# A change to a kernel

A Trainium2 kernel in raw Bass. Each change is traced through the code before it is run; then its result is given, and at the end why.

## The inputs

From the reference program:

~~~python
D_MODEL = 1024
BATCH = 1
SEQ = 256
DEPTH = 1
CTX_LEN = 256
GRID_W = 64
EPS = 1e-6
ATT_HEADS = 8
ATT_KV_HEADS = 2
ATT_GROUP = ATT_HEADS // ATT_KV_HEADS
ATT_HEAD_DIM = 64
WINDOW = 128
ATT_BLOCK = 128
ROPE_BASE = 10000.0
ROPE_AXIS_DIM = ATT_HEAD_DIM // 2
ML_HEADS = 4
ML_V_DIM = 128
ML_QK_DIM = 64
ML_CHUNK = 64
ML_CONV = 3
ATT_WIDTH = ATT_HEADS * ATT_HEAD_DIM
ATT_KV_WIDTH = ATT_KV_HEADS * ATT_HEAD_DIM
ML_WIDTH = ML_HEADS * ML_V_DIM
ML_QK_WIDTH = ML_HEADS * ML_QK_DIM
ML_GATES = 4 * ML_HEADS
MIX_WIDTH = ATT_WIDTH + ML_WIDTH
FFN_HIDDEN = -(-8 * D_MODEL // (3 * 256)) * 256
COLS = (ATT_WIDTH, ATT_KV_WIDTH, ATT_KV_WIDTH, ML_QK_WIDTH, ML_QK_WIDTH, ML_WIDTH, ML_WIDTH, ML_GATES)
IN_WIDTH = sum(COLS)
SPLIT_AT = tuple(sum(COLS[:i + 1]) for i in range(len(COLS) - 1))
CHUNK = 64
N_META = 16
WINDOW_CHUNKS = WINDOW // CHUNK
GLA_HEADS = 4
GLA_DK = 64
GLA_DV = 128
GLA_GATE_RANK = 16
GLA_GATE_TEMP = 16.0
D_FF = 2816
GLA_QK = GLA_HEADS * GLA_DK
def setup_inputs(seed=0):
    out = dict(first_inputs(seed))
    for name, value in second_inputs(seed + 1).items():
        if name != "x":
            out[name + "_2"] = value
    return out
def setup_inputs(seed=0):
    import zlib
    import numpy as np
    out = dict(_drawn_inputs(seed))
    spreads = {}
    factors = {'attn_sink': 8.0,
     'g_mlstm_out': 3.269,
     'g_post_mix': 2.784,
     'g_post_ffn': 3.209,
     'ffn1_norm_2': 6.63,
     'mix_norm_2': 4.7,
     'gla_gate_b_2': 4.784,
     'gla_out_norm_2': 24.653,
     'att_sinks_2': 64.0,
     'ffn2_norm_2': 23.16}
    for name, (base, spread) in spreads.items():
        noise = np.random.default_rng([zlib.crc32(name.encode()), seed]).standard_normal(out[name].shape)
        drawn = base * np.exp(spread * noise) if base else spread * noise
        out[name] = __import__('jax').numpy.asarray(drawn.astype(out[name].dtype))
    for name, factor in factors.items():
        out[name] = (out[name] * factor).astype(out[name].dtype)
    return out
~~~

## The kernel

This version passes the check below. Parts that the changes do not touch are left out, as marked.

~~~python
from contextlib import ExitStack
import numpy as np
import concourse.bass as bass
from concourse import mybir
F32 = mybir.dt.float32
F32R = mybir.dt.float32r
U32 = mybir.dt.uint32
ACT = mybir.ActivationFunctionType
ALU = mybir.AluOpType
ds = bass.ds
P = 128
D = 1024
KD = D // P
T = 256
L = 256
META = 16
TM = META + T
# ... lines 18 to 21 left out
HD = 64
NHEAD = 8
HALF = KH // 2
SLOT = HALF * P
RING = 4
QS = -(HD ** -0.5)
V_C, V_BADA, V_NORM, V_CONV, V_GML, V_GB, V_GO = 0, 16, 64, 128, 140, 144, 146
V_SINK1, V_SINK2, V_BG, NV = 147, 155, 163, 164
N_PRE, N_POST, N_PREF, N_POSTF, N_F1, N_MIX, N_F2, N_FIN = range(8)
PHASES = [("ada1", 4), ("win0", 1), ("win1", 1), ("win2", 1), ("win3", 1), ("win4", 1), ("ada2", 7), ("wout", 2), ("ada3", 1),
# ... lines 32 to 34 left out
COUNT = dict(PHASES)
BASE, USE = {}, {}
# ... lines 37 to 39 left out
    BASE[_name], USE[_name] = _its[_name in ADA], _use
# ... lines 41 to 46 left out
def ring_lead(g):
    name = [n for n, _ in PHASES if n not in ADA and BASE[n] <= g][-1]
    return RING_AT[name] - BASE[name]
def shape_constants():
# ... lines 51 to 79 left out
    first = [a.reshape(P, -1) for a in (perm, np.cos(ang), np.sin(ang), win, ordf, ordb, low, sel, one_row)]
# ... lines 81 to 93 left out
def program(nc, dr, out):
    with ExitStack() as root:
        def sbuf(stack, name, shape, dt=F32):
            return stack.enter_context(nc.sbuf_tensor(name, shape, dt))
        def sem(name):
            return root.enter_context(nc.semaphore(name))
# ... lines 100 to 106 left out
        R = sbuf(root, "R", [P, KD, TM])
# ... lines 108 to 112 left out
        inv = sbuf(root, "inv", [P, 512])
# ... lines 114 to 178 left out
        ffn = ExitStack()
        nH = sbuf(ffn, "nH", [P, KD, TM], F32R)
        nL = sbuf(ffn, "nL", [P, KD, TM], F32R)
# ... lines 182 to 187 stand in the diff
        hbuf = sbuf(ffn2, "hbuf", [P, 2, TM])
        ffn2.close()
        blk2 = ExitStack()
# ... lines 191 to 195 left out
        glT = sbuf(blk2, "glT", [16, TM])
        kvraw2 = sbuf(blk2, "kvraw2", [P, 2, TM])
        gkT = sbuf(blk2, "gkT", [P, 2, TM])
        gqT = sbuf(blk2, "gqT", [P, 2, T])
        gvT = sbuf(blk2, "gvT", [P, 4, TM])
        qT2 = sbuf(blk2, "qT2", [P, 4, T])
        grT = sbuf(blk2, "grT", [P, 4, T])
        gab = sbuf(blk2, "gab", [P, 2 * KD, T])
# ... lines 204 to 220 left out
        acc = root.enter_context(nc.psum_tensor("acc", [P, 4, 512], F32))
        wk = root.enter_context(nc.psum_tensor("wk", [P, 4, 512], F32))
        vec_in, tok_in, cst_in, c1_in, c2_in = (sem(n) for n in ("vec_in", "tok_in", "cst_in", "c1_in", "c2_in"))
        raw_ready = [sem(f"raw_ready{j}") for j in range(RING)]
        hi_ready, lo_ready = sem("hi_ready"), sem("lo_ready")
        mm_done = sem("mm_done")
        acc_free = [sem("acc_free0"), sem("acc_free1")]
        act_chain, dve_chain = sem("act_chain"), sem("dve_chain")
        silu_ready, mods_ready = sem("silu_ready"), sem("mods_ready")
        ada_done, ada_row, ada_cols, ada_used = sem("ada_done"), sem("ada_row"), sem("ada_cols"), sem("ada_used")
        sq5_sum = sem("sq5_sum")
        sq_ready, ssq_ps, rms_ready = sem("sq_ready"), sem("ssq_ps"), sem("rms_ready")
# ... lines 233 to 238 stand in the diff
        s_ps, s_max, p_exp, p_norm = sem("s_ps"), sem("s_max"), sem("p_exp"), sem("p_norm")
        pt_ps, pt_ready, o_ps, oh_ready, ol_ready = (sem(n) for n in ("pt_ps", "pt_ready", "o_ps", "oh_ready", "ol_ready"))
        gt_log, lf_ready, rows_ps, rows_ready = sem("gt_log"), sem("lf_ready"), sem("rows_ps"), sem("rows_ready")
        wk_arg, wk_ready = sem("wk_arg"), sem("wk_ready")
        rope_ps, rope_ready, avt_ps, avz_ready = sem("rope_ps"), sem("rope_ready"), sem("avt_ps"), sem("avz_ready")
        mvt_ps, vtok_ready, conv_ready, mqk_ready = sem("mvt_ps"), sem("vtok_ready"), sem("conv_ready"), sem("mqk_ready")
        kt_ps, ktok_ready, ks_ps, ks_ready = sem("kt_ps"), sem("ktok_ready"), sem("ks_ps"), sem("ks_ready")
        kw_ready, cst_ps, cst_ready = sem("kw_ready"), sem("cst_ps"), sem("cst_ready")
        ms_ps, mb_ps, mw_ready, z_ready, e_ready = (sem(n) for n in ("ms_ps", "mb_ps", "mw_ready", "z_ready", "e_ready"))
        a_ready, qw_ready, nd_ps, nd_used = sem("a_ready"), sem("qw_ready"), sem("nd_ps"), sem("nd_used")
        hsum_ready, hsq_ready, hss_ps, hrms = sem("hsum_ready"), sem("hsq_ready"), sem("hss_ps"), sem("hrms")
        mlo_ready, mlh_ready, mll_ready = sem("mlo_ready"), sem("mlh_ready"), sem("mll_ready")
        z_ps, z_abs, z_ln, b_ready, eb_ready = (sem(n) for n in ("z_ps", "z_abs", "z_ln", "b_ready", "eb_ready"))
        bl_ready, ed_ready, kd_ready, qk_ready = sem("bl_ready"), sem("ed_ready"), sem("kd_ready"), sem("qk_ready")
        gvt_ps, gvt_ready, kdt_ps, kdt_ready = sem("gvt_ps"), sem("gvt_ready"), sem("kdt_ps"), sem("kdt_ready")
        kv_ps, st_ready, at_ps, at_ready = sem("kv_ps"), sem("st_ready"), sem("at_ps"), sem("at_ready")
# ... lines 255 to 260 stand in the diff
        GV_BANKS = [wk[:, 2, :], wk[:, 3, :], acc[:, 2, :], acc[:, 3, :], wk[:, 2, :]]
        MV_BANKS = {2: wk[:, 0, :], 3: wk[:, 1, :], 0: wk[:, 2, :], 1: wk[:, 3, :]}
        CST_BANKS = [wk[:, 1, :], wk[:, 2, :], acc[:, 2, :], acc[:, 3, :]]
# ... lines 264 to 266 left out
        def chunk(c):
            return (0, META) if c == 0 else (META + 64 * (c - 1), META + 64 * c)
# ... lines 269 to 275 left out
        def _(sp):
# ... lines 277 to 296 left out
            def down(name, w):
                with sp.Fori(0, COUNT[name]) as i:
                    for j in range(4):
                        rows = w[SLOT * (j % 2):SLOT * (j % 2) + SLOT, ds(256 * i + P * (j // 2), P)]
                        load(name, i, j, rows.rearrange("(k p) m -> p k m", p=P))
            def gate_up(name, wg, wu, up0, behind_ada=False):
                def iteration(i):
                    for j in range(4):
                        load(name, i, j, panel(wg, 256 * i, j) if j < 2 else panel(wu, 256 * i + up0, j - 2))
                if behind_ada:
                    iteration(0)
                with sp.Fori(int(behind_ada), COUNT[name]) as i:
                    iteration(i)
# ... lines 310 to 349 left out
        def _(pool):
            pool.memset(cinq[:], 0.0)
# ... lines 352 to 358 stand in the diff
            pool.memset(avz2[:], 0.0)
            pool.memset(attm[:], 0.0).then_inc(zero2, 1)
# ... lines 361 to 366 left out
        def _(act):
# ... lines 368 to 373 left out
            def split(g, j, width, lead):
                act.wait_ge(raw_ready[j], 16 * (g + lead) + 16)
                if not (isinstance(g, int) and g == 0):
                    act.wait_ge(mm_done, 4 * g + j - 3)
                act.activation(hi[:, j, 0:width], raw[:, j, 0:width], ACT.Copy).then_inc(hi_ready, 1)
            def pipeline(name, width, evac, ahead, evac_first=False):
                first, n = BASE[name], COUNT[name]
                if n > 1:
                    with act.Fori(1, n) as i:
                        for j in range(4):
                            split(first + i, j, width, ring_lead(first))
                            evac(i - 1, j)
                for j in range(4):
                    if evac_first:
                        evac(n - 1, j)
                    if ahead:
                        split(first + n, j, ahead[j], ring_lead(first + n))
                    if not evac_first:
                        evac(n - 1, j)
            K4 = [1024] * 4
            DN = [SLOT] * 4
# ... lines 395 to 398 left out
            def multiplied(name, i, j):
                act.wait_ge(mm_done, 4 * (BASE[name] + i) + j + 1)
# ... lines 401 to 412 left out
            def norm_rms(n, width):
                act.wait_ge(ssq_ps, n + 1)
                act.activation(rms[:, 0:width], wk[:, 0, 0:width], ACT.Sqrt, bias=epsc,
                               scale=1.0 / D).then_inc(rms_ready, 1)
# ... lines 417 to 541 left out
            def square_r(k, width, t0, wait):
                act.wait_ge(*wait)
                act.activation(sq[:, k, 0:width], R[:, k, t0:t0 + width], ACT.Square).then_inc(sq_ready, 1)
            def gate_up(name, f, width, ahead):
                def evac(i, j):
                    if j == 1:
                        multiplied(name, i, j)
                        act.wait_ge(acc_free[1], USE[name] + i)
                        act.activation(sg[:, :, 0:width], acc[:, 0:2, 0:width], ACT.Silu).then_inc(acc_free[0], 1)
                    if j == 3:
                        act.wait_ge(acc_free[1], USE[name] + i + 1)
                        act.activation(gH[:, ds(2 * i, 2), 0:width], hbuf[:, :, 0:width], ACT.Copy).then_inc(gh_ready, 1)
                pipeline(name, 1024, evac, ahead)
            def normed(first, width, shift, weights=None):
                for k in range(KD):
                    if weights and k in (5, 7):
                        split(weights, (k - 1) // 2, 1024, ring_lead(weights))
                    act.wait_ge(xn_ready, first + k + 1)
                    if shift is None:
                        act.activation(nH[:, k, 0:width], sq[:, k, 0:width], ACT.Copy).then_inc(nh_ready, 1)
# ... lines 562 to 567 stand in the diff
            for k in range(KD):
                square_r(k, T, META, (r_ready, k + 1))
            for j in range(2):
                split(BASE["gu0"], j, 1024, ring_lead(BASE["gu0"]))
            norm_rms(2, T)
            ada_row2(7)
            normed(16, T, 24, BASE["gu0"])
            gate_up("gu0", 0, T, DN)
            load_sqrt(1)
# ... lines 577 to 586 stand in the diff
                        square_r(ds(2 * i + j // 2, 1), width, t0, (acc_free[j // 2], USE[name] + i + 1))
# ... lines 588 to 619 stand in the diff
            ins.then_inc(z_abs, 1)
            act.wait_ge(z_abs, 1)
            link(act.activation(tA[:], tA[:], ACT.Exp, scale=-1.0))
# ... lines 623 to 625 left out
            act.activation(avz2[0:META, 0, :, 64:128], acc[0:META, 0, 0:P].rearrange("p (g d) -> p g d", g=2), ACT.Copy)
            act.activation(avz2[:, 1:3, :, 64:128], acc[:, 0, P:3 * P].rearrange("p (t g d) -> p t g d", t=2, g=2),
                           ACT.Copy).then_inc(av2_ready, 1)
            act.wait_ge(ks2_ps, 1)
            act.activation(kS2[:], acc[:, 1, 0:TM], ACT.Copy).then_inc(ks2_ready, 1)
            for c in range(5):
                act.wait_ge(gvt_ps, c + 1)
                n = chunk(c)[1] - chunk(c)[0]
                act.activation(gvtok[0:n, c, :], GV_BANKS[c][0:n, :], ACT.Copy).then_inc(gvt_ready, 1)
            act.wait_ge(b_ready, 1)
            act.activation(tA[:], tC[:], ACT.Exp, scale=1.0 / 16)
            act.activation(tB[:], tC[:], ACT.Exp, scale=-1.0 / 16).then_inc(eb_ready, 1)
            act.wait_ge(bl_ready, 1)
            act.activation(tC[:, :, 0:208], tC[:, :, 0:208], ACT.Exp, scale=-1.0 / 16).then_inc(ed_ready, 1)
            for u in range(17):
# ... lines 641 to 644 left out
                if u >= 1:
                    n = u + 3
                    split(BASE["in2g"] + n // 4, n % 4, 1024, ring_lead(BASE["in2g"]))
                    b = UNITS[u - 1][1]
                    act.wait_ge(pt_ps, 16 + u)
                    act.activation(pT2[0:META, (u - 1) % 2, 0:P], wk[0:META, 2, 0:P], ACT.Copy)
                    act.activation(pT2[:, (u - 1) % 2, P:P * (b + 2)], wk[:, 2, P:P * (b + 2)],
# ... lines 652 to 669 stand in the diff
            grt = (tC, kdT)
            act.wait_ge(go_ps, 1)
            act.activation(og[:, 0:2, 0:T], acc[:, 0, :].rearrange("p (h t) -> p h t", h=2), ACT.Copy)
            act.activation(gsq[0][:, :, 0:T], acc[:, 0, :].rearrange("p (h t) -> p h t", h=2), ACT.Square).then_inc(go_ready, 1)
            act.wait_ge(go_ps, 2)
            act.activation(og[:, 2:4, 0:T], acc[:, 1, :].rearrange("p (h t) -> p h t", h=2), ACT.Copy).then_inc(go_cross, 1)
            act.wait_ge(go_sum, 1)
            act.activation(gsq[1][:, :, 0:T], og[:, 2:4, 0:T], ACT.Square).then_inc(go_ready, 1)
            for n in range(2):
                act.wait_ge(gss_ps, n + 1)
                act.activation(grt[n][:, :, 0:T], wk[:, 2 + n, :].rearrange("p (h t) -> p h t", h=2), ACT.Sqrt, bias=epsc,
                               scale=1.0 / P).then_inc(grms, 1)
            for n, h in enumerate(HEADS):
                act.wait_ge(yb_ready, n + 1)
                act.activation(mixH[:, 4 + h, :], og[:, n, 0:T], ACT.Copy).then_inc(ybh_ready, 1)
            pipeline("bra", 1024, nothing, K4)
            def evac_brb(i, j):
                act.wait_ge(mx_sum, j + 1)
                act.activation(nH[:, 2 * j:2 * j + 2, 0:T], gab[:, 2 * j:2 * j + 2, :], ACT.Copy).then_inc(mxh_ready, 1)
            pipeline("brb", 1024, evac_brb, K4)
            def evac_wout2(i, j):
                if j in (1, 3):
# ... lines 692 to 700 stand in the diff
        @block.vector
        def _(dve):
            chain = 0
# ... lines 704 to 708 left out
            def split(g, j, width):
                dve.wait_ge(hi_ready, 4 * g + j + 1)
                dve.tensor_tensor(lo[:, j, 0:width], raw[:, j, 0:width], hi[:, j, 0:width].bitcast(F32),
                                  ALU.subtract).then_inc(lo_ready, 1)
            def pipeline(name, width, evac, ahead, evac_first=False):
                first, n = BASE[name], COUNT[name]
                if n > 1:
                    with dve.Fori(1, n) as i:
                        for j in range(4):
                            split(first + i, j, width)
                            evac(i - 1, j)
                for j in range(4):
                    if evac_first:
                        evac(n - 1, j)
                    if ahead:
                        split(first + n, j, ahead[j])
                    if not evac_first:
                        evac(n - 1, j)
            K4 = [1024] * 4
            DN = [SLOT] * 4
# ... lines 729 to 732 left out
            def multiplied(name, i, j):
                dve.wait_ge(mm_done, 4 * (BASE[name] + i) + j + 1)
            def col(c):
                return vec[:, c:c + 1]
# ... lines 737 to 740 left out
            def norm_inv(n, width):
                dve.wait_ge(rms_ready, n + 1)
                link(dve.reciprocal(inv[:, 0:width], rms[:, 0:width]))
# ... lines 744 to 799 left out
            for n in range(4):
                src, dst = (cink[:, n], mk[:, n, :].rearrange("p (s t) -> p s t", s=2)) if n < 2 else \
# ... lines 802 to 882 left out
            for u in range(18):
# ... lines 884 to 947 left out
                if u == 16:
                    for h in range(4):
                        dve.wait_ge(mlh_ready, h + 1)
                        dve.tensor_tensor(mixL[:, 4 + h, :], hT[:, h, :], mixH[:, 4 + h, :].bitcast(F32),
                                          ALU.subtract).then_inc(mll_ready, 1)
            for j in range(4):
                split(BASE["wout"], j, 1024)
            dve.wait_ge(ada_used, 7)
# ... lines 956 to 962 stand in the diff
                        dve.scalar_tensor_tensor(out=Y[:, k, :], in0=Y[:, k, :], scalar=gmod[:, k, gain:gain + 1],
                                                 in1=inv[:, 0:T], op0=ALU.mult, op1=ALU.mult).then_inc(y_scaled, 1)
                    if k >= 1:
# ... lines 966 to 971 stand in the diff
                    dve.wait_ge(nh_ready, first + k + 1)
                    if shift is None:
                        ins = dve.tensor_tensor(nL[:, k, 0:width], sq[:, k, 0:width], nH[:, k, 0:width].bitcast(F32),
                                                ALU.subtract)
                    else:
                        ins = dve.scalar_tensor_tensor(out=nL[:, k, 0:width], in0=sq[:, k, 0:width],
                                                       scalar=mods[:, shift + k, 0:1], in1=nH[:, k, 0:width].bitcast(F32),
                                                       op0=ALU.add, op1=ALU.subtract)
                    ins.then_inc(nl_ready, 1)
                for k in range(KD):
                    if weights and k in (3, 5, 7):
                        split(weights, (k - 1) // 2, 1024)
                    dve.scalar_tensor_tensor(out=sq[:, k, 0:width], in0=R[:, k, t0:t0 + width], scalar=gain(k),
                                             in1=inv[:, 0:width], op0=ALU.mult, op1=ALU.mult).then_inc(xn_ready, 1)
                    if k >= 2:
# ... lines 987 to 992 stand in the diff
                        multiplied(name, i, j)
                        dve.wait_ge(acc_free[0], USE[name] + i + 1)
                        dve.wait_ge(lo_ready, 4 * (BASE[name] + i) + 8)
                        dve.tensor_tensor(hbuf[:, :, 0:width], sg[:, :, 0:width], acc[:, 2:4, 0:width],
                                          ALU.mult).then_inc(acc_free[1], 1)
                        dve.wait_ge(gh_ready, COUNT[name] * f + i + 1)
                        dve.tensor_tensor(gL[:, ds(2 * i, 2), 0:width], hbuf[:, :, 0:width],
                                          gH[:, ds(2 * i, 2), 0:width].bitcast(F32), ALU.subtract).then_inc(gl_ready, 1)
                pipeline(name, 1024, evac, ahead)
            def evac_half(name, width, t0):
                def evac(i, j):
                    if j in (1, 3):
                        multiplied(name, i, j)
                        k = ds(2 * i + j // 2, 1)
                        dve.scalar_tensor_tensor(out=R[:, k, t0:t0 + width], in0=acc[:, j - 1:j, 0:width], scalar=0.5,
                                                 in1=R[:, k, t0:t0 + width], op0=ALU.mult,
                                                 op1=ALU.add).then_inc(acc_free[j // 2], 1)
                return evac
            pipeline("wout", 1024, nothing, None, True)
            post_norm(1, 3)
            split(BASE["gu0"], 0, 1024)
            split_norm(2, 16, T, META, lambda k: gmod[:, k, 2:3], 24, BASE["gu0"])
            ada_columns(7)
            dve.wait_ge(ada_used, 8)
# ... lines 1017 to 1031 stand in the diff
            link(ins)
            dve.wait_ge(z_ln, 1)
            link(dve.tensor_tensor(tB[:], tB[:], tA[:], ALU.subtract))
# ... lines 1035 to 1038 left out
            dve.tensor_copy(blast[:], tC[:, :, META - 1:META + 192:64]).then_inc(b_ready, 1)
# ... lines 1040 to 1049 left out
            dve.tensor_tensor(kdT[:, :, 0:208], gkT[:, :, 0:208], tC[:, :, 0:208], ALU.mult).then_inc(kd_ready, 1)
            dve.wait_ge(kd_ready, 1)
            dve.tensor_tensor(gkT[:], gkT[:], tB[:], ALU.mult).then_inc(qk_ready, 1)
            for u in range(18):
# ... lines 1054 to 1064 left out
                                             sinkn[:, 8 + h:9 + h], ALU.add, ALU.min,
                                             negm[:, 16 + u:17 + u]).then_inc(s_max, 1)
                if u >= 2 and (u - 2) % 4 == 3:
# ... lines 1068 to 1073 stand in the diff
                    for q in range(2):
                        s = slice(64 * q, 64 * q + 64)
                        new = acc[s, c, T * t + P * q:T * t + P * q + P]
# ... lines 1077 to 1084 left out
            dve.wait_ge(zero2, 1)
            for n in range(2):
                dve.wait_ge(at_ps, n + 1)
# ... lines 1088 to 1093 stand in the diff
            for n in range(2):
                dve.wait_ge(grms, n + 1)
                link(dve.reciprocal(grt[n][:, :, 0:T], grt[n][:, :, 0:T]))
                for i in (2 * n, 2 * n + 1):
                    link(dve.scalar_tensor_tensor(out=og[:, i, 0:T], in0=og[:, i, 0:T], scalar=col(V_GO),
                                                  in1=grt[n][:, i % 2, 0:T], op0=ALU.mult, op1=ALU.mult))
                    dve.tensor_tensor(og[:, i, 0:T], og[:, i, 0:T], grT[:, HEADS[i], :], ALU.mult).then_inc(yb_ready, 1)
            for n, h in enumerate(HEADS):
                dve.wait_ge(ybh_ready, n + 1)
                dve.tensor_tensor(mixL[:, 4 + h, :], og[:, n, 0:T], mixH[:, 4 + h, :].bitcast(F32),
                                  ALU.subtract).then_inc(ybl_ready, 1)
# ... lines 1105 to 1111 left out
            def evac_brb(i, j):
# ... lines 1113 to 1115 left out
                dve.tensor_tensor(b, b, acc[:, s:s + 2, 0:T], ALU.mult).then_inc(acc_free[j % 2], 1)
                dve.wait_ge(acc_free[j % 2], USE["brb"] + j // 2 + 1)
                dve.tensor_tensor(a, a, b, ALU.add).then_inc(mx_sum, 1)
                dve.wait_ge(mxh_ready, j + 1)
                dve.tensor_tensor(nL[:, 2 * j:2 * j + 2, 0:T], a, nH[:, 2 * j:2 * j + 2, 0:T].bitcast(F32),
                                  ALU.subtract).then_inc(mxl_ready, 1)
            pipeline("bra", 1024, evac_bra, K4)
            pipeline("brb", 1024, evac_brb, K4)
            def evac_wout2(i, j):
                if j in (1, 3):
                    multiplied("wout2", i, j)
                    k = ds(4 * i + j - 1, 2)
                    dve.tensor_tensor(R[:, k, META:TM], R[:, k, META:TM], acc[:, j - 1:j + 1, 0:T],
# ... lines 1129 to 1136 stand in the diff
                dve.scalar_tensor_tensor(out=Y[:, k, :], in0=R[:, k, META:TM], scalar=col(V_NORM + KD * N_FIN + k),
                                         in1=inv[:, 0:T], op0=ALU.mult, op1=ALU.mult).then_inc(out_ready, 1)
        @block.tensor
        def _(pe):
# ... lines 1141 to 1144 left out
            def set_free(s, use):
                if not (isinstance(use, int) and use == 0):
                    pe.wait_ge(acc_free[s], use)
            def arrived(g, j):
                pe.wait_ge(lo_ready, 4 * g + j + 1)
            def pair(g, use, s, xH, xL, n, ready=None):
                set_free(s, use)
                for q in range(2):
                    half(g, s, q, xH, xL, n, ready)
# ... lines 1154 to 1165 left out
            def pairs(name, xs, n, ready=None):
                with pe.Fori(0, COUNT[name]) as i:
                    for s in range(2):
                        pair(BASE[name] + i, USE[name] + i, s, *xs, n, ready)
            def sum_squares(n, src, width, squared):
                for k in range(KD):
                    pe.wait_ge(*squared(k))
                    ins = pe.matmul(wk[:, 0, 0:width], ones, src[:, k, 0:width], start=k == 0, stop=k == KD - 1)
                ins.then_inc(ssq_ps, 1)
# ... lines 1175 to 1274 left out
            for u in range(17):
# ... lines 1276 to 1330 left out
                if u >= 1:
                    pe.wait_ge(pt_ready, u)
                    hp, b, par = UNITS[u - 1]
                    if b == 0 and par == 0 and hp >= 1:
                        pe.wait_ge(ol_ready, hp)
                    g4 = (2 * hp + par) // 4
# ... lines 1337 to 1345 stand in the diff
                        s = j // 2
                        if j % 2 == 0:
                            set_free(s, USE[name] + i)
                        arrived(BASE[name] + i, j)
                        pe.wait_ge(gl_ready, 11 * f + (6 if j % 2 == 0 else 11))
# ... lines 1351 to 1355 left out
                        ins.then_inc(mm_done, 1)
# ... lines 1357 to 1359 left out
            pairs("wout", mixed, T)
            sum_squares(1, sq, T, lambda k: (acc_free[k % 4 // 2], USE["wout"] + k // 4 + 1))
            for j in range(4):
                ada("ada3", 0, j, ADA_BANK[7], 1)
            sum_squares(2, sq, T, lambda k: (sq_ready, 8 + k + 1))
            ada_turn(7)
# ... lines 1366 to 1386 stand in the diff
                    pair(g + 1 + n, USE["in2k"] + 1 + n, s, *xs, TM if xs is allT else T)
            pe.wait_ge(c2_in, 48)
            for s in range(2):
                pe.wait_ge(acc_free[s], USE["in2g"])
            for t in range(2):
                ins = pe.matmul(wk[:, t, 0:TM], gatew[:, P * t:P * t + P], glT[:], start=True, stop=True)
# ... lines 1393 to 1397 left out
            pe.matmul(acc[:, 1, 0:TM], swap, kvraw2[:, 0, :], start=True, stop=True).then_inc(ks2_ps, 1)
# ... lines 1399 to 1444 left out
            for c in range(4):
                a, e = chunk(c)
                for t in range(2):
                    o = T * (c % 2) + P * t
                    ins = pe.transpose(wk[0:e - a, c // 2, o:o + P], kdT[:, t, a:e], ident)
                if c % 2:
                    ins.then_inc(kdt_ps, 1)
            for c in range(4):
                n = chunk(c)[1] - chunk(c)[0]
                pe.wait_ge(kdt_ready, c // 2 + 1)
                for t in range(2):
                    ins = pe.matmul(acc[:, c, T * t:T * t + T], kdtok[0:n, c, P * t:P * t + P],
# ... lines 1457 to 1478 left out
            for n, src in enumerate((tA, tB)):
                pe.wait_ge(go_ready, n + 1)
                pe.matmul(wk[:, 2 + n, :], ones, src[:, :, 0:T], start=True, stop=True).then_inc(gss_ps, 1)
            pe.wait_ge(ol_ready, 8)
            for name, k0 in (("bra", 0), ("brb", 4)):
                if k0:
                    pe.wait_ge(ybl_ready, 4)
                for j in range(4):
                    s = j % 2
                    set_free(s, USE[name] + j // 2)
                    if name == "bra" and j == 0:
                        pe.wait_ge(grms, 2)
                    arrived(BASE[name], j)
                    for kk in range(4):
                        for m in range(2):
                            w = slice(256 * kk + P * m, 256 * kk + P * m + P)
                            ins = split_mm(acc[:, 2 * s + m, 0:T], hi[:, j, w], lo[:, j, w], mixH[:, k0 + kk, :],
# ... lines 1496 to 1503 stand in the diff
            "gla_gate_w_2", "w_branch_att_2", "w_branch_gla_2", "w_out_2", "ffn2_w_gate_2", "ffn2_w_up_2", "ffn2_w_down_2"]
def kernel(**inputs):
# ... lines 1506 to 1539 left out
~~~

## The check

Each version is built for the chip and then run in the instruction-level simulator with its race detector on. The run must end, and the outputs must be finite and agree with the reference within bounds. A version can fail by a data race, a semaphore race, a deadlock, NaN or inf, wrong values, a read of memory that it has not written, or a refusal by the build. The simulator fills memory that was never written with NaN and refuses most reads of bytes that still belong to an earlier tile. The race detector takes semaphore waits and drains, with what follows from them, as order. Queue order serves between TensorE's matmuls and transposes, except in the row-tile case below; on another engine it does not order a compute instruction's write after an earlier compute instruction's read, whatever the distance. It also counts as data races, when nothing orders them, two engines on one PSUM bank and 32-partition quadrant, reads included; two matmuls from different row tiles of one tiling mode into one bank and quadrant; and two Pool instructions in which different Q7 cores both read or both write the same 16 partitions, the cores being counted from each operand's start partition. A wait on an engine's compute instruction covers its earlier compute instructions. Most reads of SBUF or PSUM bytes last written under another tensor's name are refused, padding included.

## Change 1, to the kernel above

~~~diff
--- before.py
+++ after.py
@@ -182,6 +182,7 @@
         ffn2 = ExitStack()
         sq = sbuf(ffn2, "sq", [P, KD, TM])
         Y = sbuf(ffn2, "Y", [P, KD, T])
+        xg = sbuf(ffn2, "xg", [P, KD, TM])
         gH = sbuf(ffn2, "gH", [P, KH, TM], F32R)
         gL = sbuf(ffn2, "gL", [P, KH, TM], F32R)
         sg = sbuf(ffn2, "sg", [P, 2, TM])
@@ -233,6 +234,7 @@
         xn_ready, nh_ready, nl_ready = sem("xn_ready"), sem("nh_ready"), sem("nl_ready")
         y_scaled, r_ready = sem("y_scaled"), sem("r_ready")
         gh_ready, gl_ready = sem("gh_ready"), sem("gl_ready")
+        sg_ready, h_ready = sem("sg_ready"), sem("h_ready")
         mx_sum, mxh_ready, mxl_ready = sem("mx_sum"), sem("mxh_ready"), sem("mxl_ready")
         out_ready, out_sent = sem("out_ready"), sem("out_sent")
         pads, zero2, bias_ready = sem("pads"), sem("zero2"), sem("bias_ready")
@@ -255,6 +257,7 @@
         go_cross = sem("go_cross")
         go_ps, go_sum, go_ready, gss_ps, grms = sem("go_ps"), sem("go_sum"), sem("go_ready"), sem("gss_ps"), sem("grms")
         yb_ready, ybh_ready, ybl_ready = sem("yb_ready"), sem("ybh_ready"), sem("ybl_ready")
+        gr_ready = sem("gr_ready")
         gates_ready = sem("gates_ready")
         ks2_ps, ks2_ready, av2_ps, av2_ready = sem("ks2_ps"), sem("ks2_ready"), sem("av2_ps"), sem("av2_ready")
         epsc = EPS
@@ -352,7 +355,7 @@
             pool.memset(cink[:], 0.0).then_inc(pads, 1)
             pool.wait_ge(mm_done, 4 * BASE["win4"] + 4)
             pool.memset(avz[:], 0.0).then_inc(pads, 1)
-            pool.wait_ge(mm_done, 4 * BASE["in2k"] + 2)
+            pool.wait_ge(mm_done, 4 * BASE["in2k"] + 4)
             pool.dma_start(c2[:], dr["c2"]).then_inc(c2_in, 16)
             pool.dma_start(causal[:], dr["causal"]).then_inc(c2_in, 16)
             pool.dma_start(gatew[:], dr["gla_gate_w_2"]).then_inc(c2_in, 16)
@@ -562,6 +565,18 @@
                     else:
                         act.activation(nH[:, k, 0:width], sq[:, k, 0:width], ACT.Identity,
                                        bias=mods[:, shift + k, 0:1]).then_inc(nh_ready, 1)
+            def gate_up_scaled(name, f, width, ahead):
+                def evac(i, j):
+                    if j == 1:
+                        act.wait_ge(acc_free[0], USE[name] + i + 1)
+                        act.activation(sg[:, :, 0:width], sg[:, :, 0:width], ACT.Silu).then_inc(sg_ready, 1)
+                    if j == 3:
+                        act.wait_ge(h_ready, COUNT[name] * (f - 1) + i + 1)
+                        act.activation(gH[:, ds(2 * i, 2), 0:width], hbuf[:, :, 0:width], ACT.Copy).then_inc(gh_ready, 1)
+                pipeline(name, 1024, evac, ahead)
+            def upper(first, k, width):
+                act.wait_ge(xn_ready, first + k + 1)
+                act.activation(nH[:, k, 0:width], xg[:, k, 0:width], ACT.Copy).then_inc(nh_ready, 1)
             load_sqrt(0)
             pipeline("wout", 1024, evac_wout, None, True)
             norm_rms(1, T)
@@ -577,10 +592,10 @@
             pipeline("dn0", SLOT, evac_dn0, K4, True)
             norm_rms(3, T)
             for k in range(KD):
+                upper(24, k, TM)
                 square_r(k, TM, 0, (r_ready, 8 + k + 1))
             norm_rms(4, TM)
-            normed(24, TM, None)
-            gate_up("gu1", 1, TM, DN)
+            gate_up_scaled("gu1", 1, TM, DN)
             def evac_dn(name, width, t0):
                 def evac(i, j):
                     if j in (1, 3):
@@ -588,32 +603,15 @@
                 return evac
             load_sqrt(2)
             pipeline("dn1", SLOT, evac_dn("dn1", TM, 0), MG, True)
+            for k in range(KD):
+                upper(32, k, TM)
             norm_rms(5, TM)
-            normed(32, TM, None)
-            def evac_in2k(i, j):
-                if j not in (1, 3):
-                    return
-                s = j // 2
-                multiplied("in2k", i, j)
-                src = acc[:, 2 * s:2 * s + 2, 0:TM]
-                if i == 0 and s == 0:
-                    ins = act.activation(glT[:], acc[0:16, 0, 0:TM], ACT.Copy)
-                elif i == 0:
-                    ins = act.activation(kvraw2[:], src, ACT.Copy)
-                elif i == 1:
-                    ins = act.activation(gkT[:] if s == 0 else gqT[:], src if s == 0 else src[:, :, 0:T], ACT.Copy)
-                elif i == 2:
-                    ins = act.activation(gvT[:, 2 * s:2 * s + 2, :], src, ACT.Copy)
-                elif i == 3:
-                    ins = act.activation(qT2[:, 2 * s:2 * s + 2, :], src[:, :, 0:T], ACT.Copy, scale=QS)
-                else:
-                    ins = act.activation(grT[:, 2 * s:2 * s + 2, :], src[:, :, 0:T], ACT.Silu)
-                ins.then_inc(acc_free[s], 1)
-            first = BASE["in2k"]
             for i in range(COUNT["in2k"]):
                 for j in range(4):
-                    split(first + i + 1, j, 1024, ring_lead(first))
-                    evac_in2k(i, j)
+                    split(BASE["in2k"] + i + 1, j, 1024, ring_lead(BASE["in2k"]))
+            for s in range(2):
+                act.wait_ge(acc_free[s], USE["in2g"])
+                act.activation(grT[:, 2 * s:2 * s + 2, :], grT[:, 2 * s:2 * s + 2, :], ACT.Silu).then_inc(gr_ready, 1)
             act.wait_ge(z_ps, 1)
             for t in range(2):
                 ins = act.activation(tA[:, t, :], wk[:, t, 0:TM], ACT.Abs, bias=vec[:, V_GB + t:V_GB + t + 1])
@@ -652,18 +650,14 @@
                                    ACT.Copy).then_inc(pt_ready, 1)
                     if (u - 1) % 4 == 3:
                         heads_out(4 + (u - 1) // 4, (u - 1) // 4)
-                    if u % 2 == 0:
-                        p = u // 2 - 1
-                        multiplied("in2g", p // 2, 2 * (p % 2) + 1)
-                        act.activation(gab[:, 2 * p:2 * p + 2, :], acc[:, 2 * (p % 2):2 * (p % 2) + 2, 0:T],
-                                       ACT.Copy).then_inc(acc_free[p % 2], 1)
             act.wait_ge(kdt_ps, 1)
             act.activation(kdtok[0:META, 0, :], wk[0:META, 0, 0:T], ACT.Copy)
             act.activation(kdtok[:, 1, :], wk[0:64, 0, T:512], ACT.Copy).then_inc(kdt_ready, 1)
             act.wait_ge(kdt_ps, 2)
             act.activation(kdtok[:, 2:4, :], wk[0:64, 1, :].rearrange("p (c d) -> p c d", c=2),
                            ACT.Copy).then_inc(kdt_ready, 1)
-            act.wait_ge(acc_free[1], USE["bra"])
+            for s in range(2):
+                act.wait_ge(acc_free[s], USE["bra"])
             for n in range(2):
                 act.activation(gab[:, KD * n:KD * n + KD, :], gab[:, KD * n:KD * n + KD, :], ACT.Sigmoid).then_inc(gates_ready, 1)
             gsq = (tA, tB)
@@ -692,9 +686,10 @@
                     square_r(ds(4 * i + j - 1, 2), T, META, (acc_free[j // 2], USE["wout2"] + i + 1))
             load_sqrt(3)
             pipeline("wout2", 1024, evac_wout2, K4, True)
+            for k in range(KD):
+                upper(40, k, T)
             norm_rms(6, T)
-            normed(40, T, None)
-            gate_up("gu2", 2, T, DN)
+            gate_up_scaled("gu2", 2, T, DN)
             load_sqrt(4)
             pipeline("dn2", SLOT, evac_dn("dn2", T, META), None, True)
             norm_rms(7, T)
@@ -956,7 +951,7 @@
             dve.scalar_tensor_tensor(out=gmod[:, :, 2], in0=mods[:, 32:40, 0], scalar=1.0, in1=gains(N_PREF),
                                      op0=ALU.add, op1=ALU.mult)
             link(dve.tensor_tensor(gmod[:, :, 3], mods[:, 16:24, 0], gains(N_POST), ALU.mult))
-            def post_norm(n, gain):
+            def post_norm(n, gain, ahead=lambda k: None):
                 norm_inv(n, T)
                 for k in range(KD + 1):
                     if k < KD:
@@ -966,6 +961,7 @@
                         dve.wait_ge(y_scaled, KD * (gain - 3) + k)
                         dve.tensor_tensor(R[:, k - 1, META:TM], R[:, k - 1, META:TM], Y[:, k - 1, :],
                                           ALU.add).then_inc(r_ready, 1)
+                        ahead(k - 1)
             def split_norm(n, first, width, t0, gain, shift, weights=None):
                 norm_inv(n, width)
                 def lower(k):
@@ -987,6 +983,40 @@
                         lower(k - 2)
                 lower(KD - 2)
                 lower(KD - 1)
+            def scaled(first, k, width, t0, n):
+                dve.tensor_scalar(xg[:, k, 0:width], R[:, k, t0:t0 + width], col(V_NORM + KD * n + k), None,
+                                  ALU.mult).then_inc(xn_ready, 1)
+            def scaled_lower(first, k, width):
+                dve.wait_ge(nh_ready, first + k + 1)
+                dve.tensor_tensor(nL[:, k, 0:width], xg[:, k, 0:width], nH[:, k, 0:width].bitcast(F32),
+                                  ALU.subtract).then_inc(nl_ready, 1)
+            def split_scaled(first, width, t0, n):
+                for k in range(KD + 2):
+                    if k < KD:
+                        scaled(first, k, width, t0, n)
+                    if k >= 2:
+                        scaled_lower(first, k - 2, width)
+            def tokens_inv(width, tiles=2, rows=P):
+                return inv[0:rows, 0:width].unsqueeze(1).broadcast_to([rows, tiles, width])
+            def gate_up_scaled(name, f, width, ahead):
+                def evac(i, j):
+                    if j == 1:
+                        multiplied(name, i, j)
+                        dve.tensor_tensor(sg[:, :, 0:width], acc[:, 0:2, 0:width], tokens_inv(width),
+                                          ALU.mult).then_inc(acc_free[0], 1)
+                    if j == 3:
+                        multiplied(name, i, j)
+                        dve.wait_ge(lo_ready, 4 * (BASE[name] + i) + 8)
+                        dve.tensor_tensor(hbuf[:, :, 0:width], acc[:, 2:4, 0:width], tokens_inv(width),
+                                          ALU.mult).then_inc(acc_free[1], 1)
+                        dve.wait_ge(acc_free[1], USE[name] + i + 1)
+                        dve.wait_ge(sg_ready, COUNT[name] * (f - 1) + i + 1)
+                        dve.tensor_tensor(hbuf[:, :, 0:width], hbuf[:, :, 0:width], sg[:, :, 0:width],
+                                          ALU.mult).then_inc(h_ready, 1)
+                        dve.wait_ge(gh_ready, COUNT[name] * f + i + 1)
+                        dve.tensor_tensor(gL[:, ds(2 * i, 2), 0:width], hbuf[:, :, 0:width],
+                                          gH[:, ds(2 * i, 2), 0:width].bitcast(F32), ALU.subtract).then_inc(gl_ready, 1)
+                pipeline(name, 1024, evac, ahead)
             def gate_up(name, f, width, ahead):
                 def evac(i, j):
                     if j == 3:
@@ -1017,15 +1047,43 @@
             link(dve.tensor_tensor(gmod[:, :, 4], mods[:, 40:48, 0], gains(N_POSTF), ALU.mult))
             gate_up("gu0", 0, T, DN)
             pipeline("dn0", SLOT, nothing, K4, True)
-            post_norm(3, 4)
-            split_norm(4, 24, TM, 0, lambda k: col(V_NORM + KD * N_F1 + k), None)
-            gate_up("gu1", 1, TM, DN)
+            def next_tokens(k):
+                dve.wait_ge(r_ready, KD + k + 1)
+                scaled(24, k, TM, 0, N_F1)
+                if k >= 2:
+                    scaled_lower(24, k - 2, TM)
+            post_norm(3, 4, next_tokens)
+            scaled_lower(24, KD - 2, TM)
+            scaled_lower(24, KD - 1, TM)
+            norm_inv(4, TM)
+            gate_up_scaled("gu1", 1, TM, DN)
             pipeline("dn1", SLOT, evac_half("dn1", TM, 0), MG, True)
             dve.wait_ge(acc_free[1], USE["in2k"])
-            split_norm(5, 32, TM, 0, lambda k: col(V_NORM + KD * N_MIX + k), None)
+            split_scaled(32, TM, 0, N_MIX)
+            norm_inv(5, TM)
+            def evac_in2k(i, j):
+                if j not in (1, 3):
+                    return
+                s = j // 2
+                multiplied("in2k", i, j)
+                src = acc[:, 2 * s:2 * s + 2, :]
+                all_inv, frame_inv = tokens_inv(TM), inv[:, META:TM].unsqueeze(1).broadcast_to([P, 2, T])
+                if i == 0 and s == 0:
+                    ins = dve.tensor_tensor(glT[:], acc[0:16, 0, 0:TM], inv[0:16, 0:TM], ALU.mult)
+                elif i == 3:
+                    ins = dve.scalar_tensor_tensor(out=qT2[:, 2 * s:2 * s + 2, :], in0=src[:, :, 0:T], scalar=QS, in1=frame_inv,
+                                                   op0=ALU.mult, op1=ALU.mult)
+                else:
+                    to = {(0, 1): kvraw2, (1, 0): gkT, (1, 1): gqT, (2, 0): gvT[:, 0:2], (2, 1): gvT[:, 2:4],
+                          (4, 0): grT[:, 0:2], (4, 1): grT[:, 2:4]}[i, s]
+                    width = T if (i, s) in ((1, 1), (4, 0), (4, 1)) else TM
+                    ins = dve.tensor_tensor(to[:, :, 0:width], src[:, :, 0:width], all_inv if width == TM else frame_inv,
+                                            ALU.mult)
+                ins.then_inc(acc_free[s], 1)
             for i in range(COUNT["in2k"]):
                 for j in range(4):
                     split(BASE["in2k"] + i + 1, j, 1024)
+                    evac_in2k(i, j)
             dve.wait_ge(z_abs, 1)
             for t in range(2):
                 ins = dve.tensor_scalar(tB[:, t, :], wk[:, t, 0:TM], col(V_GB + t), 0.0, ALU.add, ALU.min)
@@ -1068,6 +1126,11 @@
                     heads_lower(4 + (u - 2) // 4, (u - 2) // 4)
                 if 1 <= u <= 16:
                     split(BASE["in2g"] + (u + 3) // 4, (u + 3) % 4, 1024)
+                if u >= 2 and u % 2 == 0 and u <= 16:
+                    p = u // 2 - 1
+                    multiplied("in2g", p // 2, 2 * (p % 2) + 1)
+                    dve.tensor_tensor(gab[:, 2 * p:2 * p + 2, :], acc[:, 2 * (p % 2):2 * (p % 2) + 2, 0:T],
+                                      inv[:, META:TM].unsqueeze(1).broadcast_to([P, 2, T]), ALU.mult).then_inc(acc_free[p % 2], 1)
             for c in range(4):
                 dve.wait_ge(kv_ps, c + 1)
                 for t in range(2):
@@ -1088,6 +1151,7 @@
                 dve.copy_predicated(attm[:, 2 * n:2 * n + 2].rearrange("p h c i -> p (h c) i"), causal[0:64],
                                     wk[0:64, n, :].rearrange("p (m i) -> p m i", m=8)).then_inc(at_ready, 1)
             grt = (tC, kdT)
+            dve.wait_ge(gr_ready, 2)
             dve.wait_ge(go_cross, 1)
             dve.tensor_tensor(og[:, 2:4, 0:T], og[:, 2:4, 0:T], acc[:, 3, :].rearrange("p (h t) -> p h t", h=2),
                               ALU.add).then_inc(go_sum, 1)
@@ -1129,8 +1193,9 @@
                                       ALU.add).then_inc(acc_free[j // 2], 1)
             pipeline("wout2", 1024, evac_wout2, K4, True)
             dve.wait_ge(acc_free[1], USE["gu2"])
-            split_norm(6, 40, T, META, lambda k: col(V_NORM + KD * N_F2 + k), None)
-            gate_up("gu2", 2, T, DN)
+            split_scaled(40, T, META, N_F2)
+            norm_inv(6, T)
+            gate_up_scaled("gu2", 2, T, DN)
             pipeline("dn2", SLOT, evac_half("dn2", T, META), None, True)
             norm_inv(7, T)
             for k in range(KD):
@@ -1337,9 +1402,15 @@
                     vs = slice(64, 192) if par == 0 else slice(0, P)
                     transposed_out(par, b, [(avz[:, t, g4, vs], pT[:, (u - 1) % 2, P * t:P * t + P])
                                                    for t in range(4)])
-            def gate_up(name, first, t0, width):
+            def gate_up(name, first, t0, width, sums=None):
                 xs = (lambda k: nH[:, k, t0:t0 + width], lambda k: nL[:, k, t0:t0 + width])
-                pairs(name, xs, width, (nl_ready, first, 1))
+                if sums:
+                    pair(BASE[name], USE[name], 0, *xs, width, (nl_ready, first, 1))
+                    sums()
+                    pair(BASE[name], USE[name], 1, *xs, width)
+                with pe.Fori(1 if sums else 0, COUNT[name]) as i:
+                    for s in range(2):
+                        pair(BASE[name] + i, USE[name] + i, s, *xs, width, None if sums else (nl_ready, first, 1))
             def down(name, f, width):
                 with pe.Fori(0, COUNT[name]) as i:
                     for j in range(4):
@@ -1366,21 +1437,20 @@
             gate_up("gu0", 16, 0, T)
             down("dn0", 0, T)
             sum_squares(3, sq, T, lambda k: (acc_free[k % 2], USE["dn0"] + k // 2 + 1))
-            sum_squares(4, sq, TM, lambda k: (sq_ready, 16 + k + 1))
-            gate_up("gu1", 24, 0, TM)
+            gate_up("gu1", 24, 0, TM, lambda: sum_squares(4, sq, TM, lambda k: (sq_ready, 16 + k + 1)))
             down("dn1", 1, TM)
-            sum_squares(5, sq, TM, lambda k: (sq_ready, 24 + k + 1))
             allT = (lambda k: nH[:, k, :], lambda k: nL[:, k, :])
             frames = (lambda k: nH[:, k, META:TM], lambda k: nL[:, k, META:TM])
             g = BASE["in2k"]
             set_free(0, USE["in2k"])
             for q in range(2):
                 arrived(g, q)
-                pe.wait_ge(nl_ready, 32 + 4 * (q + 1))
                 for kk in range(4):
                     k, w = 4 * q + kk, slice(16 * kk, 16 * kk + 16)
+                    pe.wait_ge(nl_ready, 32 + k + 1)
                     ins = split_mm(acc[0:16, 0, 0:TM], hi[:, q, w], lo[:, q, w], nH[:, k, :], nL[:, k, :], k == 0, k == KD - 1)
                 ins.then_inc(mm_done, 1)
+            sum_squares(5, sq, TM, lambda k: (sq_ready, 24 + k + 1))
             pair(g, USE["in2k"], 1, *allT, TM)
             for n, (a, b) in enumerate(((allT, frames), (allT, allT), (frames, frames), (frames, frames))):
                 for s, xs in enumerate((a, b)):
@@ -1496,8 +1566,7 @@
                                            mixL[:, k0 + kk, :], kk == 0, kk == 3)
                     ins.then_inc(mm_done, 1)
             pairs("wout2", (lambda k: nH[:, k, 0:T], lambda k: nL[:, k, 0:T]), T, (mxl_ready, 0, 0.5))
-            sum_squares(6, sq, T, lambda k: (sq_ready, 32 + k // 2 + 1))
-            gate_up("gu2", 40, 0, T)
+            gate_up("gu2", 40, 0, T, lambda: sum_squares(6, sq, T, lambda k: (sq_ready, 32 + k // 2 + 1)))
             down("dn2", 2, T)
             sum_squares(7, sq, T, lambda k: (sq_ready, 36 + k + 1))
 _WEIGHTS = ["w_ada", "w_in", "w_out", "w_ffn_in", "w_ffn_out", "ffn1_w_gate_2", "ffn1_w_up_2", "ffn1_w_down_2", "w_in_2",
~~~

### Trace

1. The hunks, in order.
 - New SBUF `xg` [P, 8, 272], 8704 B per partition, inside `ffn2`.
 - New semaphores `sg_ready`, `h_ready`, `gr_ready`.
 - The Pool wait before the `c2` loads goes from +2 to +4.
 - ACT gains `gate_up_scaled` and `upper`. It loses `evac_in2k` and the `gab` evacuation, and gains an in-place Silu of `grT` and a wait on both `acc_free` before the Sigmoid.
 - DVE gains `scaled`, `scaled_lower`, `tokens_inv`, `gate_up_scaled`, `evac_in2k`, the `gab` evacuation at even u and `wait_ge(gr_ready, 2)`.
 - PE runs `sum_squares` 4 and 6 after slot 0 of the first gate/up group, and 5 after the two `glT` halves.

2. Counts. `sq_ready` is at 16 after norm 2. Norm 4 adds 8 (24), dn1 adds 8 (32), wout2 adds 4 (36) and dn2 adds 8. The PE waits start from 16, 24, 32 and 36, so they agree. `xn_ready`, `nh_ready` and `nl_ready` run 24, 32, 40, 48, matching `first`.

3. Does the new order at norm 4 deadlock? At k=0 DVE adds into R (`r_ready` 9) and waits for 9, then `scaled` gives `xn_ready` 25. ACT's `upper(24,0)` gives `nh_ready` 25 and squares R[0]. At k=2 `scaled_lower(24,0)` waits for 25, already on its way. At k=7 it lowers 5, and 6 and 7 follow, reaching `nl_ready` 32. Only then does `norm_inv(4)` wait for `rms_ready` 5. PE's slot-0 pair needs `nl_ready` up to 32 and the splits made ahead in dn0, then sums. The cycle does not close.

4. `gate_up_scaled`, gu1.
 - Trip i=0: DVE writes `sg` from acc banks 0,1 and raises `acc_free[0]` to USE+1. ACT waits for that and applies Silu. DVE writes `hbuf` from banks 2,3, waits for its own `acc_free[1]` USE+1 and for `sg_ready` 1, multiplies, and raises `h_ready` to 1. ACT copies, `gh_ready` reaches 12, and DVE writes `gL`.
 - Is the next `hbuf` write ordered after the `gL` read? `wait_ge(lo_ready, 4*(BASE+i)+8)` names the split issued after that read, and a wait on a compute instruction covers earlier compute instructions of the engine.
 - Is the next `sg` write ordered after the product? The `gh_ready` wait follows ACT's `h_ready` wait.
 - Last trip i=10: `sg_ready` 11, `h_ready` 11, `gh_ready` 22. In gu2 the bases are 11, 11 and 22. These agree.

5. Operands. Each new tensor_tensor has one PSUM input and one SBUF input, and its outputs are in SBUF. The Trainium skill's PSUM page says a second tensor input from PSUM reads as zeros, which no line here does. Start partitions are all 0. `tensor_scalar(..., None, ALU.mult)` matches the argument order of the existing call with one operation absent.

6. Space: `xg` adds 8704 B. The total cannot be formed, because `KH` and the other stacks are left out.

7. Aliasing of `blk2` with `ffn2`. Can `glT` or `c2` land on `sq` while PE sums it? DVE's `norm_inv(5)` waits for `rms_ready` 6, which follows the last sum, and Pool's +4 is reached only by the s=1 pair issued after the sum. The reads of `xg` end before `nl_ready` 40, which PE waited for. This closes.

8. Algebra. All in2k results are multiplied: `glT`, `kvraw2`, `gkT`, `gqT`, `gvT`, `qT2` (with QS) and `grT`. Widths: (1,1), i=3 and i=4 use `frame_inv`, as PE gives them `frames`. `grT` has Silu after its scale, and DVE waits for `gr_ready` 2 before use. `gab` is scaled before Sigmoid. `inv` must survive until u=16; the printed lines write it only in `norm_inv`.

9. wk bank 0. Sum 4 writes it after `sq_ready` 17, which ACT gives after norm_rms(3). The gate matmuls to wk 0,1 wait for `acc_free` at USE["in2g"], raised by DVE after `rms_ready` 6. Ordered.

10. Moved `gab` evacuation. For p = 0..7 at u = 2..16, DVE waits for in2g's `mm_done` and reads acc[:, 0:2] (p even) or acc[:, 2:4] (p odd). At u=16, p=7: banks 2 and 3, `acc_free[1]` at USE["bra"]. At u=14, p=6: banks 0 and 1. The split just before is index 19, while PE's pair p=7 needs index 15, so the wait does not starve itself on printed lines.

11. Who next writes acc? PE, after the attention loop: `pe.matmul(acc[:, c, T * t:T * t + T], kdtok...)` for c = 0..3, all four banks. The printed wait is `pe.wait_ge(kdt_ready, c // 2 + 1)`. ACT raises `kdt_ready` after its u loop. In the earlier version that loop held the `gab` reads, ACT's last acc reads, so `kdt_ready` covered them. Now the readers are on DVE. Does ACT wait for DVE's p=7 read before `kdt_ready`? Its new waits on `acc_free[s]` at USE["bra"] stand after both kdt copies, before the Sigmoid.

12. Other chains for step 11.
 - ACT at u=16 waits for `pt_ps` 32, which rests on the normalisation of unit 15, not on the evacuation.
 - `heads_out(7, 3)` needs only PE's output. DVE's answer to it, at u=17, reaches PE at `pe.wait_ge(ol_ready, 8)`, after the kv matmuls.
 - The transposes of `kdT` go to wk banks, and `kd_ready` is raised before the loop.
 - `set_free` for bra comes later still.
 - PE lines 1399 to 1444, with the second loop, are left out; a wait on `acc_free` there would close this. No printed line does.
 - For c=2,3 `kdt_ready` 2 is also from ACT alone.

13. Consequence: PE's kv write to acc banks 2 and 3 has no printed order after DVE's p=7 read of the same banks and quadrants. The skill's PSUM page calls a TensorE write against a VectorE read of one bank and quadrant a collision, and the race detector counts it too.

14. Weighing. Counts, gate/up handshakes, aliasing and algebra hold. The move of the `gab` reads from ACT to DVE drops an order that `kdt_ready` had carried. With the unseen PE lines as the remaining doubt, the forecast is a data race between the `gab` evacuation and the kv matmuls.

Verdict before the run: it fails with a data race (chance of passing: 36 in 100).

### Result

The version failed with a data race.

~~~text
PsumBankConflict: PSUM bank conflict (core 0): PE WRITE(acc) and the earlier DVE READ(acc) both use PSUM bank 2, partitions 0-31, and nothing orders them: the earlier instruction is DVE instruction #773 and engine PE is only synchronized with DVE instructions through #771.
Prior Instruction I-3234 : DVE TensorTensor wait:S[mm_done]>=184 out=[dt.float32@gab_set+3584:[[4096, 128], [1, 512]]] in=[dt.float32@acc_set+1024:[[2048, 128], [512, 2], [1, 256]], dt.float32@inv_set+16:[[512, 128], [0, 2], [1, 256]]] op=AluOpType.mult  update:S[acc_free1]++1
Current Instruction I-6665 :  PE Matmult wait:S[kdt_ready]>=2 out=[dt.float32@acc_set+1024:[[2048, 128], [1, 256]]] in=[dt.float32@gvtok_set+1024:[[2560, 64], [1, 256]], dt.float32@kdtok_set+512:[[1024, 64], [1, 128]]] start_tensor_calc=True stop_tensor_calc=True tile_size=(64, 128) tile_position=(0, 0) 
~~~

## Trying a fix

Steps 11 and 13 found this: I-3234 is the p=7 `gab` read, DVE #773, and I-6665 the c=2 kv matmul, waiting only for `kdt_ready` 2, with PE synchronized through #771. PE must also wait for `acc_free` of each bank pair at `USE["bra"]`.

~~~diff
--- before.py
+++ after.py
@@ -1523,4 +1523,5 @@
                 n = chunk(c)[1] - chunk(c)[0]
                 pe.wait_ge(kdt_ready, c // 2 + 1)
+                pe.wait_ge(acc_free[c // 2], USE["bra"])
                 for t in range(2):
                     ins = pe.matmul(acc[:, c, T * t:T * t + T], kdtok[0:n, c, P * t:P * t + P],
~~~

`acc_free[0]` and `acc_free[1]` reach `USE["bra"]` with the DVE reads for p=6 and p=7, so banks 0 to 3 are covered before the kv writes. DVE raises both inside its u loop, which likely needs only PE work issued earlier, so no cycle is expected. The bra increments need `mm_done` from later matmuls and stay ordered. No count or space changes; a later fault hidden by this one is the main risk. Chance of passing: 85 in 100.

The patched version passed the check.

The run confirms that the check passes with a wait on `acc_free` before the kv matmuls; the patched version was not run on a chip. The patch cures the fault and keeps the `gab` move, giving up only the unsafe overlap. The waits at c = 1 and c = 3 repeat those before them. The try's "must" is too strong for slot 0: the p=6 read at u=14 stands before the DVE splits of u=15 and u=16, so it is DVE #770 or earlier, and the message has PE synchronized through #771. Only the wait on `acc_free[1]` adds the missing order, though no run tested it alone. That DVE needs only earlier PE work guessed at left-out lines, as the forecast's "likely" says.

## Why change 1 failed

The rule comes from the check: two engines on one PSUM bank and 32-partition quadrant need an order. Before the change ACT made the `gab` reads ahead of its kdt copies, so its `kdt_ready` increments covered them for PE.

By the Trainium skill's PSUM page, an overlap on a chip raises `PSUM_COLLISION` and can give wrong reads. An early kv write would also spoil the branch gates.

The trace in hindsight. The forecast before the change was right, by the real cause. Step 11 decided it: `kdt_ready` covered the ACT reads, not DVE's p=7 read; step 12 ruled out the other printed chains. Step 5 is false: "Each new tensor_tensor has one PSUM input and one SBUF input". `scaled_lower`, the product of `hbuf` and `sg` and the `gL` subtraction take two SBUF inputs, and no PSUM input. Step 12 left open a wait in the left-out PE lines; the message settles that none reaches DVE #773. Bank 3 in step 13 is not named by the message, but the same read covers it, so it is likely exposed too. The patched version passed, so the check met no second fault.

To carry over. When a PSUM evacuation moves to another engine, find the accesses by other engines to each of its banks and quadrants, here the next TensorE write, and check that waits order them against the new reader, directly or through other engines, since a semaphore of the old engine may have carried the order only through that engine's program order.
